# A change to a kernel

A Trainium2 kernel in raw Bass. Each change is traced through the code before it is run; then its result is given, and at the end why.

## The inputs

From the reference program:

~~~python
D_MODEL = 1024
BATCH = 1
SEQ = 1024
DEPTH = 1
D_MIX = D_MODEL
ATT_HEADS = 8
HEAD_DIM = 64
D_ATT = ATT_HEADS * HEAD_DIM
D_CONV = D_MIX - D_ATT
DILATED_PATTERNS = ((128, 1), (512, 4), (2048, 16))
ROPE_THETA = 500000.0
ROT_DIM = HEAD_DIM // 4
CONV_WIDTH = 31
N_MEM = 256
XATT_HEADS = 4
XATT_HEAD_DIM = D_MODEL // XATT_HEADS
D_FF = 4 * D_MODEL
D_IN = 3 * D_ATT + 2 * D_CONV
EPS = 1e-6
NEG_INF = -1e30
GRID_W = 64
N_ATT_HEADS = 8
ATT_HEAD_DIM = 64
D_ATT_2 = N_ATT_HEADS * ATT_HEAD_DIM
WIN_H_MAX = 8
WIN_W = 16
Q_BLOCK_W = 16
KV_BLOCK_W = Q_BLOCK_W + WIN_W
N_COL_BLOCKS = GRID_W // Q_BLOCK_W
D_REC = D_MODEL
N_REC_BLOCKS = 16
REC_BLOCK = D_REC // N_REC_BLOCKS
CONV_W = 4
LRU_C = 8.0
N_DIR = 2
D_FF_2 = 4 * D_MODEL
D_IN_2 = 3 * D_ATT_2 + 2 * D_REC + 2 * D_MODEL
SPLITS = [int(v) for v in np.cumsum([D_ATT_2, D_ATT_2, D_ATT_2, D_REC, D_REC, D_MODEL])]
_drawn_inputs = setup_inputs
def setup_inputs(seed=0):
    out = dict(first_inputs(seed))
    for name, value in second_inputs(seed + 1).items():
        if name != "x":
            out[name + "_2"] = value
    return out
def setup_inputs(seed=0):
    import zlib
    import numpy as np
    out = dict(_drawn_inputs(seed))
    spreads = {}
    factors = {'norm_mix_g': 4.801,
     'conv_ln_g': 3.589,
     'conv_ln_b': 3.203,
     'norm_x_g': 8.0,
     'norm_mem_g': 8.0,
     'norm_mlp_g': 7.876,
     'rpb_2': 56.895,
     'b_rg_a_2': 28.092,
     'b_rg_i_2': 8.0}
    for name, (base, spread) in spreads.items():
        noise = np.random.default_rng([zlib.crc32(name.encode()), seed]).standard_normal(out[name].shape)
        drawn = base * np.exp(spread * noise) if base else spread * noise
        out[name] = __import__('jax').numpy.asarray(drawn.astype(out[name].dtype))
    for name, factor in factors.items():
        out[name] = (out[name] * factor).astype(out[name].dtype)
    return out
~~~

## The kernel

This version passes the check below. Parts that the changes do not touch are left out, as marked.

~~~python
from contextlib import ExitStack, contextmanager
import numpy as np
import concourse.bass as bass
from concourse import mybir
F32 = mybir.dt.float32
F32R = mybir.dt.float32r
ALU = mybir.AluOpType
ACT = mybir.ActivationFunctionType
AX = mybir.AxisListType
P = 128
SEQ = 1024
D = 1024
KB = D // P
# ... lines 14 to 16 left out
DH = 64
# ... lines 18 to 29 left out
ROUNDS = {}
# ... lines 31 to 34 left out
    ROUNDS[_name] = _at
    _at += _n
N_ROUNDS = _at
PARAMS = {}
# ... lines 39 to 43 left out
    PARAMS[_name] = _at
    _at += _n
N_PARAMS = _at
B_Q, B_K, B_V, B_U, B_Y, B_GA, B_GR = 0, 4, 8, 12, 20, 28, 36
# ... lines 48 to 64 left out
    before = [0]
    for st in range(16):
# ... lines 67 to 69 left out
def loop(engine, start, end, per_turn):
    before = {t: t.count for t in per_turn}
    with engine.Fori(start, end) as i:
        for t, n in per_turn.items():
            t.loops.append(i * n - start * n if start else i * n)
        yield i
        for t, n in per_turn.items():
            assert t.count - before[t] == n, (t.sem, "counts per turn:", t.count - before[t], "not", n)
            t.loops.pop()
    for t, n in per_turn.items():
        t.count = before[t] + n * (end - start)
def build(nc, io):
    with ExitStack() as ctx:
# ... lines 83 to 96 left out
        B_hi, B_lo = at("B_hi", o_b, [KB, SEQ], F32R), at("B_lo", o_b + 32768, [KB, SEQ], F32R)
        H = at("H", o_h, [KB, SEQ])
# ... lines 99 to 101 left out
        rstd = at("rstd", o_rstd, [SEQ])
        acc = at("acc", o_acc, [SEQ])
        T = [at(f"t{i}", o_t + i * KIB4, [SEQ]) for i in range(3)]
        par = at("par", o_const, [N_PARAMS])
# ... lines 106 to 133 left out
        RU, RC = T[1], at("RU", o_h, [SEQ])
# ... lines 135 to 148 left out
        names = ("params raw0 raw1 w_split products free0 free1 x_in0 x_in1 "
                 "norm_hi norm_sq norm_lo norm_acc stats std sq2 mean2 std1 "
                 "gate turned roped v_copied conv_done conv_stored mask_in "
                 "staged scores masked probs probs_t copied_t pv attended zeroed "
                 "ln_sum ln_mean ln_centred ln_sq ln_added ln_var ln_std ln_scaled ln_act ln_hi ln_lo "
                 "o_turned o_hi o_lo x_back "
# ... lines 155 to 161 stand in the diff
                 "o2_turned o2_hi o2_lo "
                 "y_ready y_out lam_exp lam_ready b2_free act_chain dve_chain pool_chain").split()
        S = {n: sem(n) for n in names}
        raw_in = [S["raw0"], S["raw1"]]
        free = [S["free0"], S["free1"]]
        def pcol(name, i=0):
            start = i + PARAMS[name]
            return par[:, bass.ds(start, 1)] if not isinstance(start, int) else par[:, start:start + 1]
        def block_of(t, k):
            return t[:, k, :] if isinstance(k, int) else t[:, bass.ds(k, 1), :].rearrange("p a b -> p (a b)")
# ... lines 172 to 177 left out
        def _(sp):
            sp.dma_start(par[:], io["params"]).then_inc(S["params"], 16)
            for t, n in ((ident, "ident"), (ones_d, "ones_d"), (ones_c, "ones_c"), (rot, "rot")):
                sp.dma_start(t[:], io[n]).then_inc(S["params"], 16)
            for i in range(2):
                sp.dma_start(H[:, 4 * i:4 * i + 4, :], io["x"][:, 4 * i:4 * i + 4, :]).then_inc(S[f"x_in{i}"], 16)
            def load(j, s):
                sp.dma_start(raw[:, s].rearrange("p a b -> p (a b)"), io["weights"][j]).then_inc(raw_in[s], 16)
            def rounds(start, end):
                with sp.Fori(start, end) as q:
                    for s in range(2):
                        sp.wait_ge(S["w_split"], 2 * q + s - 1)
                        load(2 * q + s, s)
            for s in range(2):
                load(s, s)
            rounds(1, ROUNDS["rec_in"])
            r0 = ROUNDS["rec_in"]
            for m in range(2):
# ... lines 196 to 200 left out
                sp.dma_start(WG[m][:].rearrange("p a b -> p (a b)"), io["w_gates"][m]).then_inc(S[f"wg{m}"], 16)
            with sp.Fori(1, 4) as i:
                for par_ in range(2):
                    m = 2 * i + par_
                    sp.wait_ge(S["r_gates"], 4 * m - 4)
                    sp.dma_start(WG[par_][:].rearrange("p a b -> p (a b)"), io["w_gates"][m]).then_inc(S[f"wg{par_}"], 16)
# ... lines 207 to 210 left out
            for m in range(KB):
                sp.wait_ge(S["y_ready"], m + 1)
                sp.dma_start(io["y"][:, m, :], H[:, m, :]).then_inc(S["y_out"], 16)
            sp.wait_ge(S["y_out"], 16 * KB)
        @block.gpsimd
        def _(pool):
# ... lines 217 to 251 left out
            pool.wait_ge(S["products"], 2 * (ROUNDS["qkv"] + 6))
# ... lines 253 to 256 left out
            pool.wait_ge(S["r_lo"], KB)
# ... lines 258 to 262 left out
        def _(pe):
            T_products = S["products"]
            def job(q, s, x, kblocks=KB, order=None, ready=None, width=SEQ, turned=False):
                pe.wait_ge(S["w_split"], 2 * q + s + 1)
                if not (isinstance(q, int) and q == 0):
                    pe.wait_ge(free[s], q)
                hi, lo = x
                order = order or list(range(kblocks))
                if turned:
                    for r in range(width // P):
                        for k in order:
                            for i, (a, b) in enumerate(((hi, w_hi), (lo, w_hi), (hi, w_lo))):
                                last = pe.matmul(PJ[s][:, P * r:P * r + P], a[:, k, P * r:P * r + P], b[:, s, k, :],
                                                 start=(k == order[0] and i == 0), stop=(k == order[-1] and i == 2))
                    last.then_inc(T_products, 1)
                    return
                step = min(width, HALF)
                for k in order:
                    if ready and ready[1][k] is not None:
                        pe.wait_ge(ready[0], ready[1][k])
                    for i, (w, b) in enumerate(((w_hi, hi), (w_hi, lo), (w_lo, hi))):
                        for c in range(0, width, step):
                            last = pe.matmul(PJ[s][:, c:c + step], w[:, s, k, :], b[:, k, c:c + step],
                                             start=(k == order[0] and i == 0), stop=(k == order[-1] and i == 2))
                last.then_inc(T_products, 1)
            def rounds(name, n, x0, x1=None, stats=None, **kw):
                q0 = ROUNDS[name] if isinstance(name, str) else name
                x1 = x1 or x0
                job(q0, 0, x0, **kw)
                if stats is not None:
                    stats()
                job(q0, 1, x1, **kw)
                kw.pop("ready", None)
                if n > 1:
                    with pe.Fori(q0 + 1, q0 + n) as q:
                        job(q, 0, x0, **kw)
                        job(q, 1, x1, **kw)
            def norm_stats(n):
                def run():
# ... lines 302 to 306 left out
                    for h in range(2):
                        last = pe.matmul(PX[:, HALF * h:HALF * h + HALF], ones_d[:], acc[:, HALF * h:HALF * h + HALF],
# ... lines 309 to 313 left out
            A, B = (A_hi, A_lo), (B_hi, B_lo)
            pe.wait_ge(S["params"], 80)
            rounds("glu", 4, A, stats=norm_stats(0), ready=norm_ready(0))
            with pe.Fori(0, 2) as mm:
                def turn(i):
                    g = 6 * mm + i
                    pe.wait_ge(free[i % 2], 3 * mm + (ROUNDS["qkv"] + i // 2 + 1))
# ... lines 321 to 333 left out
                for i in range(6):
                    job(3 * mm + (ROUNDS["qkv"] + i // 2), i % 2, A)
                    if i:
                        turn(i - 1)
                turn(5)
                pe.wait_ge(S["v_copied"], 2 * mm + 2)
# ... lines 340 to 347 stand in the diff
                            pe.wait_ge(masked, 16 * m + (st - 1))
                        w = P * tiles[t]
                        for c in range(0, w, HALF):
                            n = min(HALF, w - c)
                            keys = kt[:, bass.ds(m, 1), P * first[t] + c:P * first[t] + c + n].rearrange("p a b -> p (a b)")
                            last = pe.matmul(PJ[h][:, c:c + n], stages[h][:], keys, start=True, stop=True)
                        last.then_inc(scores, 1)
# ... lines 355 to 361 left out
                    def values(st):
                        t, h = st // 2, st % 2
                        pe.wait_ge(copied_t, pb[16] * m + pb[st + 1])
                        if st >= 2:
                            pe.wait_ge(attended, 16 * m + (st - 1))
                        for k in range(tiles[t]):
                            vals = v[:, first[t] + k, bass.ds(2 * DH * m + DH * h, DH)]
# ... lines 369 to 383 stand in the diff
            pe.wait_ge(S["ln_sum"], 1)
            for h in range(2):
                last = pe.matmul(PX[:, HALF * h:HALF * h + HALF], ones_c[:], T[0][:, HALF * h:HALF * h + HALF],
                                 start=True, stop=True)
# ... lines 388 to 402 left out
            ready = list(range(KB))
            ready_sem = S["ln_lo"]
            rounds("w_out", 4, A, ready=(ready_sem, [None] * 4 + [1, 2, 3, 4]))
            q0 = ROUNDS["xq"]
            job(q0, 0, B, ready=norm_ready(1))
            norm_stats(1)()
            job(q0, 1, B)
            job(q0 + 1, 0, B)
            pe.wait_ge(S["m_acc"], 1)
            pe.matmul(PX[:, 1024:1024 + N_MEM], ones_d[:], macc[:], start=True, stop=True).then_inc(S["m_stat"], 1)
            job(q0 + 1, 1, B)
            with pe.Fori(q0 + 2, q0 + 4) as q:
                job(q, 0, B)
                job(q, 1, B)
# ... lines 417 to 420 left out
            pe.wait_ge(free[0], ROUNDS["xo"])
            pe.wait_ge(free[1], ROUNDS["xo"])
            def x_score(i):
                h, t = i // TT, i % TT
                if i >= 2:
                    pe.wait_ge(S["x_exp"], i - 1)
# ... lines 427 to 430 left out
            def x_turn(i):
                pe.wait_ge(S["x_probs"], i + 1)
                if i >= 2:
                    pe.wait_ge(S["x_copied"], i - 1)
# ... lines 435 to 438 left out
            def x_values(g):
                h, c = g // 2, HALF * (g % 2)
                pe.wait_ge(S["x_copied"], 4 * g + 4)
# ... lines 442 to 457 left out
            rounds("xo", 4, B, ready=(S["x_lo"], [4 * (k // 2) + 3 + k % 2 for k in range(KB)]))
            def mlp(name, x, u, n, layer):
                q0 = ROUNDS[name]
                u_ready = lambda c: (S["u_lo"], [8 * c + (32 * layer + k + 1) for k in range(KB)])
                rounds(q0, 4, x, stats=norm_stats(n), ready=norm_ready(n))
                rounds(q0 + 4, 4, u, ready=u_ready(0))
                with pe.Fori(1, FF_CHUNKS) as c:
                    for i in range(4):
                        for s in range(2):
                            job(8 * c + (q0 + i), s, x)
                    for i in range(4):
                        for s in range(2):
                            job(8 * c + (q0 + 4 + i), s, u, ready=u_ready(c) if i == 0 and s == 0 else None)
            mlp("ff", A, B, 2, 0)
            def rec_round(m, slot, first=False):
                q = m + ROUNDS["rec_in"]
                job(q, 0, A, ready=norm_ready(3) if first else None)
                if first:
                    norm_stats(3)()
                job(q, 1, A)
                pe.wait_ge(S["r_conv"], m + 1)
                pe.wait_ge(S[f"wg{slot}"], (m // 2 + 1) * 16 if isinstance(m, int) else wg_value)
                for d in range(2):
                    for g in range(2):
                        if d or not first:
                            pe.wait_ge(S["r_sig"], 4 * m + (2 * d + g - 1))
# ... lines 484 to 487 left out
                        last.then_inc(S["r_gates"], 1)
            rec_round(0, 0, first=True)
            rec_round(1, 1)
            with pe.Fori(1, 4) as i:
# ... lines 492 to 498 stand in the diff
                    if i == 3:
                        pe.wait_ge(S["v2_copied"], 2 * mm + 1)
                    for t in range(TT):
                        last = pe.transpose(PX[:, P * t:P * t + P], T[2][:, P * t:P * t + P], ident[:])
                    last.then_inc(S["v2_turned"], 1)
                for i in range(6):
                    job(3 * mm + (ROUNDS["qkv2"] + i // 2), i % 2, A)
# ... lines 506 to 508 left out
            pe.wait_ge(S["b2_done"], 12)
            attention(K, V, QZ2, P2, PT2, NB_FIRST, NB_TILES,
                      ("staged2", "scores2", "masked2", "probs2", "probs_t2", "copied_t2", "pv2", "attended2"))
            turn_output(S["o2_turned"], S["o2_lo"], S["o2_hi"])
# ... lines 513 to 520 stand in the diff
        @block.scalar
        def _(act):
            chain = Tally(act, S["act_chain"])
            def take_waits():
# ... lines 525 to 531 stand in the diff
            def norm_block(n, m, gain, hi=None):
                if hi is not None:
                    scale = ln1_gain[:, bass.ds(m, 1)] if gain == "ln1_g" else pcol(gain, m)
                    tallies["norm_hi"](act.activation(block_of(hi, m), block_of(H, m), ACT.Copy, scale=scale))
                if not (isinstance(m, int) and n == 0 and m == 0):
                    act.wait_ge(S["norm_acc"], m + 8 * n)
                take_waits()
                if n == 3:
                    tallies["sq2"](act.activation(T[0][:], block_of(H, m), ACT.Square, scale=pcol("final_g", m)))
                    take_waits()
                tallies["norm_sq"](act.activation(T[2][:], block_of(H, m), ACT.Square))
            def norm_std(n):
                act.wait_ge(S["stats"], n + 1)
                tallies["std"](act.activation(rstd[:], PX[:, 0:SEQ], ACT.Sqrt, bias=eps))
            act.wait_ge(S["params"], 80)
            act.wait_ge(S["zeroed"], 1)
            lam = par[:, PARAMS["lam"]:PARAMS["lam"] + 16]
# ... lines 549 to 557 left out
            act.dma_start(cosT[:], io["cos"]).then_inc(S["mask_in"], 16)
            act.dma_start(sinT[:], io["sin"]).then_inc(S["mask_in"], 16)
            with loop(act, 0, 4, {tallies["gate"]: 1}) as i:
                evacuated(i + ROUNDS["glu"], 1)
                tallies["gate"](act.activation(T[1][:], T[0][:], ACT.Sigmoid))
            def store_conv(tile, n):
                act.wait_ge(S["conv_done"], n)
                tallies["conv_stored"](act.activation(block_of(U, tile), cacc[:], ACT.Copy))
# ... lines 566 to 572 left out
            act.dma_start(MK[:], io["dilated_mask"]).then_inc(S["mask_in"], 16)
            def soft_step(m, st, tiles, scale, probs_buf, pt_buf, sems):
                t, h = st // 2, st % 2
                masked, probs_t, pv = (S[n] for n in sems[:3])
                probs, copied_t = tallies[sems[3]], tallies[sems[4]]
                w = P * tiles[t]
                act.wait_ge(masked, 16 * m + (st + 1))
# ... lines 580 to 611 left out
            act.dma_start(H[:], io["x"]).then_inc(S["x_back"], 16)
            q0 = ROUNDS["w_out"]
            act.wait_ge(S["ln_lo"], 4)
            act.dma_start(MT[:].rearrange("p a b -> p (a b)"), io["mem"]).then_inc(S["mem_in"], 16)
            per = {tallies["norm_hi"]: 2, tallies["norm_sq"]: 2}
# ... lines 617 to 628 left out
            with act.Fori(0, 4) as i:
                for s in range(2):
                    wait_job(act, i + ROUNDS["xk"], s)
                    act.activation(block_of(XKT, 2 * i + s), PJ[s][:, 0:N_MEM], ACT.Copy).then_inc(free[s], 1)
            with act.Fori(0, 4) as i:
                for s in range(2):
                    wait_job(act, i + ROUNDS["xv"], s)
                    act.activation(XV[:, :, bass.ds(2 * P * i + P * s, P)],
                                   PJ[s][:, 0:N_MEM].rearrange("p (r c) -> p r c", c=P), ACT.Copy).then_inc(free[s], 1)
            def x_exp(i):
# ... lines 639 to 662 left out
            with loop(act, 0, 4, per) as i:
                for s in range(2):
                    evacuated(i + ROUNDS["xo"], s)
                    norm_block(2, 2 * i + s, "mlp_g", A_hi)
            def mlp(name, u, n, gain, hi, layer):
                q0 = ROUNDS[name]
                norm_std(n)
                def up(c, i, s):
                    evacuated(8 * c + i + q0, s)
                    m = 2 * i + s
                    tallies["u_hi"](act.activation(block_of(u[0], m), T[s][:], ACT.Square))
                    tallies["u_sq"](act.activation(T[s][:], T[s][:], ACT.Square))
                with loop(act, 0, FF_CHUNKS, {tallies["u_hi"]: 8, tallies["u_sq"]: 8}) as c:
                    with loop(act, 0, 4, {tallies["u_hi"]: 2, tallies["u_sq"]: 2}) as i:
                        up(c, i, 0)
                        up(c, i, 1)
                per = {tallies["norm_sq"]: 2}
                if n == 2:
                    per[tallies["sq2"]] = 2
                if hi is not None:
                    per[tallies["norm_hi"]] = 2
                with loop(act, 0, 4, per) as i:
                    for s in range(2):
                        evacuated(i + (q0 + 8 * (FF_CHUNKS - 1) + 4), s)
                        norm_block(n + 1, 2 * i + s, gain, hi)
            mlp("ff", (B_hi, B_lo), 2, "ln1_g", A_hi, 0)
            act.wait_ge(S["norm_acc"], 32)
            act.wait_ge(S["norm_lo"], 32)
            act.dma_start(io["x_spill"], H[:]).then_inc(S["spilled"], 16)
            act.wait_ge(S["mean2"], 1)
            tallies["std"](act.activation(rstd[:], T[0][:], ACT.Sqrt))
            tallies["std1"](act.activation(T[1][:], PX[:, 0:SEQ], ACT.Sqrt, bias=eps))
# ... lines 695 to 705 stand in the diff
                    act.wait_ge(S["r_gates"], 4 * m + (2 * d + 1))
                    tallies["r_sig"](act.activation(R_[d][:], PX[:, 0:SEQ], ACT.Sigmoid, bias=pcol("b_rg_a", m + 8 * d)))
                    act.wait_ge(S["r_gates"], 4 * m + (2 * d + 2))
                    tallies["r_sig"](act.activation(I_[d][:], PX[:, 1024:2048], ACT.Sigmoid, bias=pcol("b_rg_i", m + 8 * d)))
                for d in range(2):
                    chain(act.activation(Z_[d][:], R_[d][:], ACT.Tanh, scale=lru_c[:, bass.ds(m + 8 * d, 1)]))
                for d in range(2):
                    if d:
                        act.wait_ge(S["r_sq"], 2 * m + 1)
                    tallies["r_z"](act.activation(T[2][:], R_[d][:], ACT.Exp, scale=lru_s[:, bass.ds(m + 8 * d, 1)]))
                    tallies["r_z"](act.activation(R_[d][:], R_[d][:], ACT.Exp, scale=lru_e[:, bass.ds(m + 8 * d, 1)]))
                for d in range(2):
                    act.wait_ge(S["r_sq"], 2 * m + (d + 1))
                    tallies["r_root"](act.activation(Z_[d][:], Z_[d][:], ACT.Sqrt))
# ... lines 720 to 732 stand in the diff
            act.activation(small[:, 9:10], small[:, 8:9], ACT.Copy).then_inc(S["b2_free"], 1)
            with loop(act, 0, 2, {tallies["b2_done"]: 6, tallies["v2_copied"]: 2}) as mm:
                for i in range(6):
                    evacuated(3 * mm + (ROUNDS["qkv2"] + i // 2), i % 2)
                    kind, m = i % 3, 2 * mm + i // 3
                    if kind == 0:
                        tallies["b2_done"](act.activation(T[2][:], T[i % 2][:], ACT.Identity, bias=pcol("b_in", m + B_V)))
                    elif kind == 1:
                        tallies["b2_done"](act.activation(block_of(Q, m), T[i % 2][:], ACT.Identity,
                                                          bias=small[:, bass.ds(m + 72, 1)], scale=DH ** -0.5))
                    else:
                        tallies["b2_done"](act.activation(block_of(K, m), T[i % 2][:], ACT.Identity, bias=pcol("b_in", m + B_K)))
# ... lines 745 to 750 stand in the diff
                act.dma_start(BE[h][:].rearrange("p a b -> p (a b)"), io["rel_bias"][h]).then_inc(S["bias_in"], 16)
            with loop(act, 0, 3, {tallies["probs2"]: 16, tallies["copied_t2"]: parts_before(NB_TILES)[16]}) as m:
                for st in range(16):
                    soft_step(m, st, NB_TILES, 1.0, P2, PT2, ("masked2", "probs_t2", "pv2", "probs2", "copied_t2"))
                act.wait_ge(S["masked2"], 16 * m + 16)
                for h in range(2):
                    act.dma_start(BE[h][:].rearrange("p a b -> p (a b)"), io["rel_bias"][2 * m + (2 + h)]).then_inc(S["bias_in"], 16)
            for st in range(16):
                soft_step(3, st, NB_TILES, 1.0, P2, PT2, ("masked2", "probs_t2", "pv2", "probs2", "copied_t2"))
            for m in range(4):
                act.wait_ge(S["o2_turned"], m + 1)
                tallies["o2_hi"](act.activation(B_hi[:, m, :], PJ[m % 2], ACT.Copy))
            def fetch(m, s):
                act.dma_start(T[1 + s][:], block_of(io["mixed_spill"], m)).then_inc(S[f"mixed_in{s}"], 16)
            with loop(act, 0, 4, {tallies["g_sig"]: 2}) as i:
                for s in range(2):
                    m = 2 * i + s
                    fetch(m, s)
                    gate(B_GA, m + ROUNDS["att_out"], m)
# ... lines 770 to 778 stand in the diff
                    norm_block(4, 2 * i + s, "ln2_g", B_hi)
            mlp("ff2", (A_hi, A_lo), 4, None, None, 1)
            norm_std(5)
        @block.vector
        def _(dve):
            chain = Tally(dve, S["dve_chain"])
            ones = ("norm_lo norm_acc roped conv_done masked attended ln_sum ln_centred ln_added ln_scaled ln_lo o_lo "
                    "mean2 m_acc m_norm m_lo x_max x_probs x_lo u_lo r_conv r_sq r_out r_lo att_sum split_lo "
                    "masked2 attended2 o2_lo y_ready lam_ready").split()
            tl = {n: Tally(dve, S[n]) for n in ones}
            def take(q, s, out, in1, op=ALU.mult):
                wait_job(dve, q, s)
                dve.tensor_tensor(out, PJ[s], in1, op).then_inc(free[s], 1)
            def norm_block(n, m, gain, hi=None, lo=None):
                if lo is not None:
                    scale = ln1_gain[:, bass.ds(m, 1)] if gain == "ln1_g" else pcol(gain, m)
                    dve.wait_ge(S["norm_hi"], m + (8 * n + 1))
                    tl["norm_lo"](dve.scalar_tensor_tensor(block_of(lo, m), block_of(H, m), scale,
                                                           f32(block_of(hi, m)), ALU.mult, ALU.subtract))
                if n == 3:
                    dve.wait_ge(S["sq2"], m + 1)
                    chain(dve.tensor_tensor(T[1][:], T[1][:], T[0][:], ALU.add))
                dve.wait_ge(S["norm_sq"], m + (8 * n + 1))
                tl["norm_acc"](dve.tensor_tensor(acc[:], acc[:], T[2][:], ALU.add))
            def norm_std(n):
                dve.wait_ge(S["std"], n + 1)
                chain(dve.reciprocal(rstd[:], rstd[:]))
            def tap(tile, order):
                j = ([MID] + [j for j in range(TAPS) if j != MID])[order]
                w = par[:, bass.ds(tile + (PARAMS["conv_w"] + CONV_BLOCKS * j), 1)]
                u = lambda a, b: U[:, bass.ds(tile, 1), a:b].rearrange("p a b -> p (a b)")
# ... lines 810 to 818 left out
            chain(dve.tensor_scalar(small[:, 72:76], par[:, PARAMS["b_in"]:PARAMS["b_in"] + 4], DH ** -0.5, None, ALU.mult))
            final_g, ln1_g = (par[:, PARAMS[n]:PARAMS[n] + KB] for n in ("final_g", "ln1_g"))
# ... lines 821 to 843 left out
            with loop(dve, 0, 4, {chain: 1}) as i:
# ... lines 845 to 848 left out
                dve.wait_ge(free[0], q + 1)
# ... lines 850 to 869 left out
            def soft_steps(m, first_tiles, tiles, scale, probs_buf, mask, sems, between=None):
                scores, probs_t, pv = (S[n] for n in sems[:3])
                masked, attended = tl[sems[3]], tl[sems[4]]
# ... lines 873 to 895 left out
            with loop(dve, 0, 2, {chain: 64 + 30, tl["masked"]: 32, tl["attended"]: 32, tl["conv_done"]: 1}) as mm:
                for sub in range(2):
# ... lines 898 to 900 left out
                    soft_steps(2 * mm + sub, [0] * TT, [TT] * TT, DH ** -0.5, P1,
                               lambda t, h: MK[:, SEQ - P - P * t:2 * SEQ - P - P * t],
                               ("scores", "probs_t", "pv", "masked", "attended"), between)
                dve.wait_ge(S["conv_stored"], mm + 3)
            chain(dve.tensor_tensor(T[0][:], U[:, 0, :], U[:, 1, :], ALU.add))
            chain(dve.tensor_tensor(T[0][:], T[0][:], U[:, 2, :], ALU.add))
            tl["ln_sum"](dve.tensor_tensor(T[0][:], T[0][:], U[:, 3, :], ALU.add))
            dve.wait_ge(S["ln_mean"], 1)
            for c in range(CONV_BLOCKS):
                tl["ln_centred"](dve.tensor_tensor(U[:, c, :], U[:, c, :], PX[:, 0:SEQ], ALU.subtract))
            dve.wait_ge(S["ln_sq"], 2)
            tl["ln_added"](dve.tensor_tensor(T[0][:], T[1][:], T[2][:], ALU.add))
            for c in (2, 3):
                dve.wait_ge(S["ln_sq"], c + 1)
                tl["ln_added"](dve.tensor_tensor(T[0][:], T[0][:], T[1 + c % 2][:], ALU.add))
            for m in range(4):
                dve.wait_ge(S["o_hi"], m + 1)
                tl["o_lo"](dve.tensor_tensor(A_lo[:, m, :], PJ[m % 2], f32(A_hi[:, m, :]), ALU.subtract))
            dve.wait_ge(S["ln_std"], 1)
            chain(dve.reciprocal(acc[:], acc[:]))
            for c in range(CONV_BLOCKS):
                tl["ln_scaled"](dve.tensor_tensor(U[:, c, :], U[:, c, :], acc[:], ALU.mult))
# ... lines 923 to 929 stand in the diff
                    per[tl["norm_lo"]] = 2
                chain(dve.memset(acc[:], 0.0))
# ... lines 932 to 939 stand in the diff
            residual("w_out", 1, "x_g", B_hi, B_lo)
            norm_std(1)
            q0 = ROUNDS["xq"]
            def xq_round(i):
                for s in range(2):
                    take(q0 + i, s, XQ[:, 2 * i + s, :], rstd[:])
            xq_round(0)
            dve.wait_ge(S["m_sq"], 1)
            tl["m_acc"](dve.tensor_reduce(macc[:], MSQ[:].rearrange("p k t -> p t k"), AX.X, ALU.add))
            xq_round(1)
            dve.wait_ge(S["m_std"], 1)
            chain(dve.reciprocal(mstd[:], mstd[:]))
            for k in range(KB):
                done = tl["m_norm"] if k == KB - 1 else chain
                done(dve.scalar_tensor_tensor(MT[:, k, :], MT[:, k, :], pcol("mem_g", k), mstd[:], ALU.mult, ALU.mult))
            dve.wait_ge(S["m_hi"], 1)
            tl["m_lo"](dve.tensor_tensor(ML[:], MT[:], f32(MH[:]), ALU.subtract))
            xq_round(2)
            xq_round(3)
            def x_norm(i):
                h = i % 2
                dve.wait_ge(S["x_exp"], i + 1)
                chain(dve.reciprocal(rinv[:, h:h + 1], rsum[:, h:h + 1]))
                tl["x_probs"](dve.tensor_scalar(XP[h][:], XP[h][:], rinv[:, h:h + 1], None, ALU.mult))
            def x_out(g):
                for f in range(2):
                    dve.wait_ge(S["x_hi"], 2 * g + f + 1)
                    c, k = HALF * (g % 2), 2 * (g // 2) + f
                    tl["x_lo"](dve.tensor_tensor(B_lo[:, k, c:c + HALF], PX[:, 1024 + HALF * f:1024 + HALF * f + HALF],
                                                 f32(B_hi[:, k, c:c + HALF]), ALU.subtract))
            for i in range(X_HEADS * TT):
# ... lines 971 to 973 left out
                tl["x_max"](dve.tensor_scalar(nmx[:, h:h + 1], mx[:, h:h + 1], -X_DH ** -0.5, None, ALU.mult))
# ... lines 975 to 978 left out
            residual("xo", 2, "mlp_g", A_hi, A_lo)
            def mlp(name, u, n, gain, hi, lo, layer):
                q0 = ROUNDS[name]
                norm_std(n)
                def up(c):
                    with loop(dve, 0, 4, {tl["u_lo"]: 2}) as i:
                        for s in range(2):
                            m = 2 * i + s
                            wait_job(dve, 8 * c + i + q0, s)
                            dve.scalar_tensor_tensor(T[s][:], PJ[s], 0.0, rstd[:], ALU.max, ALU.mult).then_inc(free[s], 1)
                            dve.wait_ge(S["u_sq"], 8 * c + m + (32 * layer + 1))
                            tl["u_lo"](dve.tensor_tensor(block_of(u[1], m), T[s][:], f32(block_of(u[0], m)), ALU.subtract))
                with loop(dve, 0, FF_CHUNKS - 1, {tl["u_lo"]: 8}) as c:
                    up(c)
                    with dve.Fori(0, 4) as i:
                        for s in range(2):
                            take(8 * c + i + (q0 + 4), s, block_of(H, 2 * i + s), block_of(H, 2 * i + s), ALU.add)
                up(FF_CHUNKS - 1)
                residual(q0 + 8 * (FF_CHUNKS - 1) + 4, n + 1, gain, hi, lo)
            mlp("ff", (B_hi, B_lo), 2, "ln1_g", A_hi, A_lo, 0)
            dve.wait_ge(S["stats"], 4)
            chain(dve.tensor_scalar(T[0][:], PX[:, 0:SEQ], EPS, EPS * EPS, ALU.mult, ALU.add))
# ... lines 1001 to 1026 stand in the diff
                    way = slice(None, None, -1 if d else 1)
                    chain(dve.tensor_tensor_scan(Z_[d][:, way], R_[d][:, way], I_[d][:, way], 0.0, ALU.mult, ALU.add))
                chain(dve.tensor_tensor(Z_[0][:], Z_[0][:], Z_[1][:], ALU.add))
                dve.wait_ge(S["r_y"], m + 1)
# ... lines 1031 to 1044 stand in the diff
            dve.wait_ge(S["b2_free"], 1)
            with dve.Fori(0, 2) as mm:
                for i in range(6):
                    if i >= 2:
# ... lines 1049 to 1054 stand in the diff
                if NB_TILES[t] == 5:
                    return BI[h][:].rearrange("p a b -> p (a b)")
                return BE[h][:, d0:d0 + 8, :].rearrange("p a b -> p (a b)")
            with loop(dve, 0, 4, {chain: 4 + 32, tl["masked2"]: 16, tl["attended2"]: 16}) as m:
                dve.wait_ge(S["bias_in"], 32 * m + 32)
                for h in range(2):
                    chain(dve.tensor_tensor(BE[h][:], BE[h][:], CM[:].rearrange("p (a b) -> p a b", a=1).to_broadcast([P, 16, GRID_W]), ALU.add))
                for h in range(2):
                    chain(dve.tensor_tensor(BI[h][:], BE[h][:, 3:3 + NB_ROWS, :], RM[:], ALU.add))
                soft_steps(m, NB_FIRST, NB_TILES, 1.0, P2, nb_mask,
                           ("scores2", "probs_t2", "pv2", "masked2", "attended2"))
            for m in range(4):
                dve.wait_ge(S["o2_hi"], m + 1)
                tl["o2_lo"](dve.tensor_tensor(B_lo[:, m, :], PJ[m % 2], f32(B_hi[:, m, :]), ALU.subtract))
# ... lines 1069 to 1089 stand in the diff
                tl["y_ready"](dve.scalar_tensor_tensor(H[:, m, :], H[:, m, :], pcol("lnf_g", m), rstd[:], ALU.mult, ALU.mult))
    return nc
def dilated_mask():
    dist = np.arange(MASK_W)[None, :] - (SEQ - P) - np.arange(P)[:, None]
# ... lines 1094 to 1120 left out
def tiles_of(w):
    n_in, n_out = w.shape
    return w.reshape(n_in // P, P, n_out // P, P).transpose(2, 1, 0, 3).reshape(n_out // P, P, n_in)
def paired(a, b):
    return np.stack([a, b], 1).reshape(-1, P, D)
def lay_out(i):
    def two(n):
        return i[n][0]
    def ff(up, down):
        u, d = tiles_of(up), down.reshape(FF_CHUNKS, D, D)
        return np.concatenate([part for c in range(FF_CHUNKS) for part in (u[KB * c:KB * c + KB], tiles_of(d[c]))])
    w1, w2 = tiles_of(two("w_in")), tiles_of(two("w_in_2"))
    qkv = lambda w: np.stack([w[8:12], w[0:4], w[4:8]], 1).reshape(-1, P, D)
    att = np.concatenate([tiles_of(two("w_att_o_2")), np.zeros((KB, P, D // 2), np.float32)], 2)
# ... lines 1135 to 1142 stand in the diff
    params = np.concatenate([c.reshape(-1, P) for c in cols]).T
    gates = np.zeros((KB, P, 4, P), np.float32)
    for g, n in enumerate(("w_rg_a_2", "w_rg_i_2")):
        w = i[n][0]
# ... lines 1147 to 1163 left out
def kernel(**inputs):
# ... lines 1165 to 1168 left out
    io = {n: nc.dram_tensor(n, a.shape, F32, kind="ExternalInput").ap() for n, a in arrays.items()}
    io["y"] = nc.dram_tensor("y", (P, KB, SEQ), F32, kind="ExternalOutput").ap()
    for n in ("x_spill", "mixed_spill"):
        io[n] = nc.dram_tensor(n, (P, KB, SEQ), F32, kind="Internal").ap()
    io["std_spill"] = nc.dram_tensor("std_spill", (P, SEQ), F32, kind="Internal").ap()
    build(nc, io)
# ... lines 1175 to 1177 left out
~~~

## The check

Each version is built for the chip and then run in the instruction-level simulator with its race detector on. The run must end, and the outputs must be finite and agree with the reference within bounds. A version can fail by a data race, a semaphore race, a deadlock, NaN or inf, wrong values, a read of memory that it has not written, or a refusal by the build. The simulator fills memory that was never written with NaN and refuses most reads of bytes that still belong to an earlier tile.

## Change 1, to the kernel above

~~~diff
--- before.py
+++ after.py
@@ -155,7 +155,7 @@
                  "mem_in m_sq m_acc m_stat m_std m_norm m_hi m_lo "
                  "x_scores x_max x_exp x_probs x_turned x_copied x_pv x_hi x_lo "
                  "u_hi u_sq u_lo spilled std_out std_in "
-                 "wg0 wg1 r_biased r_conv r_gates r_sig r_z r_sq r_root r_y r_out r_hi r_lo "
+                 "wg0 wg1 r_conv r_gates r_sig r_z r_sq r_root r_y r_out r_hi r_lo "
                  "g_sig mixed_out0 mixed_out1 mixed_in0 mixed_in1 att_sum split_hi split_lo x_back2 "
                  "b2_done v2_turned v2_copied bias_in masks2 "
                  "scores2 masked2 probs2 probs_t2 copied_t2 pv2 attended2 staged2 "
@@ -340,8 +340,8 @@
             def attention(kt, v, stages, probs_buf, pt_buf, first, tiles, sems):
                 staged, scores, masked, probs, probs_t, copied_t, pv, attended = (S[n] for n in sems)
                 pb = parts_before(tiles)
-                with pe.Fori(0, 4) as m:
-                    def score(st):
+                def head_pair(m, more=True):
+                    def score(st, m=m):
                         t, h = st // 2, st % 2
                         pe.wait_ge(staged, 16 * m + (st + 1))
                         if st >= 2:
@@ -369,15 +369,24 @@
                             last = pe.matmul(PX[:, 1024 + HALF * h:1024 + HALF * h + DH], pt_buf[h][:, k, :], vals,
                                              start=(k == 0), stop=(k == tiles[t] - 1))
                         last.then_inc(pv, 1)
-                    score(0)
+                    if isinstance(m, int) and m == 0:
+                        score(0)
                     for st in range(16):
                         if st < 15:
                             score(st + 1)
+                        elif more:
+                            pe.wait_ge(masked, 16 * m + 15)
+                            score(0, m + 1)
                         if st:
                             values(st - 1)
                         turn(st)
                     values(15)
-                    pe.wait_ge(attended, 16 * m + 16)
+                    pe.wait_ge(masked, 16 * m + 16)
+                head_pair(0)
+                with pe.Fori(1, 3) as m:
+                    head_pair(m)
+                head_pair(3, more=False)
+                pe.wait_ge(attended, 64)
             pe.wait_ge(S["roped"], 8)
             attention(K, V, QZ1, P1, PT1, [0] * TT, [TT] * TT,
                       ("staged", "scores", "masked", "probs", "probs_t", "copied_t", "pv", "attended"))
@@ -492,7 +501,12 @@
                 wg_value = 16 * i + 16
                 rec_round(2 * i, 0)
                 rec_round(2 * i + 1, 1)
-            rounds("rec_out", KB, B, A, ready=(S["r_lo"], [k + 1 for k in range(KB)]))
+            q0 = ROUNDS["rec_out"]
+            job(q0, 0, A)
+            job(q0, 1, B, ready=(S["r_lo"], [k + 1 for k in range(KB)]))
+            with pe.Fori(q0 + 1, q0 + KB) as q:
+                job(q, 0, A)
+                job(q, 1, B)
             with pe.Fori(0, 2) as mm:
                 def turn_v(i):
                     pe.wait_ge(S["b2_done"], 6 * mm + (i + 1))
@@ -513,8 +527,8 @@
             q0 = ROUNDS["att_out"]
             pe.wait_ge(S["o2_lo"], 4)
             with pe.Fori(q0, q0 + KB) as q:
-                job(q, 0, B, kblocks=4)
-                job(q, 1, A)
+                job(q, 0, A)
+                job(q, 1, B, kblocks=4)
             rounds("w_out2", 4, A, ready=(S["split_lo"], [k + 1 for k in range(KB)]))
             mlp("ff2", B, A, 4, 1)
             norm_stats(5)()
@@ -525,7 +539,7 @@
                 act.activation(small[:, 10:11], small[:, 8:9], ACT.Copy)
             tallies = {n: Tally(act, S[n]) for n in (
                 "norm_hi norm_sq std sq2 std1 gate v_copied conv_stored probs copied_t ln_sq ln_std ln_act ln_hi o_hi "
-                "m_sq m_std m_hi x_exp x_copied x_hi u_hi u_sq r_biased r_sig r_z r_root r_y r_hi "
+                "m_sq m_std m_hi x_exp x_copied x_hi u_hi u_sq r_sig r_z r_root r_y r_hi "
                 "lam_exp g_sig split_hi v2_copied probs2 copied_t2 o2_hi b2_done").split()}
             def evacuated(q, s):
                 act.wait_ge(free[s], q + 1)
@@ -695,11 +709,9 @@
             act.dma_start(io["std_spill"], T[1][:]).then_inc(S["std_out"], 16)
             act.wait_ge(S["lam_ready"], 1)
             act.wait_ge(S["spilled"], 16)
-            with loop(act, 0, KB, {tallies["r_biased"]: 1, tallies["r_y"]: 1, tallies["r_sig"]: 4, tallies["r_z"]: 4,
+            with loop(act, 0, KB, {tallies["r_y"]: 1, tallies["r_sig"]: 4, tallies["r_z"]: 4,
                                    tallies["r_root"]: 2, tallies["r_hi"]: 1, chain: 2}) as m:
                 q = m + ROUNDS["rec_in"]
-                evacuated(q, 0)
-                tallies["r_biased"](act.activation(RC[:], T[0][:], ACT.Identity, bias=pcol("b_in", m + B_U)))
                 evacuated(q, 1)
                 tallies["r_y"](act.activation(acc[:], T[0][:], ACT.Gelu_apprx_tanh, bias=pcol("b_in", m + B_Y)))
                 for d in range(2):
@@ -720,13 +732,13 @@
                 act.wait_ge(S["r_out"], m + 1)
                 tallies["r_hi"](act.activation(block_of(B_hi, m), Z_[0][:], ACT.Copy))
             def gate(bias_block, q, m):
-                evacuated(q, 1)
+                evacuated(q, 0)
                 tallies["g_sig"](act.activation(T[0][:], T[0][:], ACT.Sigmoid, bias=pcol("b_in", m + bias_block)))
             with loop(act, 0, 4, {tallies["g_sig"]: 2}) as i:
                 for s in range(2):
                     m = 2 * i + s
                     gate(B_GR, m + ROUNDS["rec_out"], m)
-                    evacuated(m + ROUNDS["rec_out"], 0)
+                    evacuated(m + ROUNDS["rec_out"], 1)
                     act.dma_start(block_of(io["mixed_spill"], m), T[1 + s][:]).then_inc(S[f"mixed_out{s}"], 16)
             for s in range(2):
                 act.wait_ge(S[f"mixed_out{s}"], 16 * 4)
@@ -745,6 +757,7 @@
                         act.wait_ge(S["v2_turned"], 2 * mm + (i // 3 + 1))
                         dst = V[:, :, bass.ds(2 * P * mm + P * (i // 3), P)]
                         tallies["v2_copied"](act.activation(dst, PX[:, 0:SEQ].rearrange("p (t c) -> p t c", c=P), ACT.Copy))
+            act.dma_start(acc[:], io["std_spill"]).then_inc(S["std_in"], 16)
             act.dma_start(CM[:], io["col_mask"]).then_inc(S["masks2"], 16)
             act.dma_start(RM[:].rearrange("p a b -> p (a b)"), io["row_mask"]).then_inc(S["masks2"], 16)
             for h in range(2):
@@ -770,9 +783,11 @@
                     act.wait_ge(S["att_sum"], m + 1)
             for k in range(KB):
                 tallies["split_hi"](act.activation(A_hi[:, k, :], H[:, k, :], ACT.Copy))
+                if k:
+                    act.wait_ge(S["split_lo"], k)
+                    act.dma_start(H[:, k - 1, :], io["x_spill"][:, k - 1, :]).then_inc(S["x_back2"], 16)
             act.wait_ge(S["split_lo"], KB)
-            act.dma_start(H[:], io["x_spill"]).then_inc(S["x_back2"], 16)
-            act.dma_start(T[1][:], io["std_spill"]).then_inc(S["std_in"], 16)
+            act.dma_start(H[:, KB - 1, :], io["x_spill"][:, KB - 1, :]).then_inc(S["x_back2"], 16)
             with loop(act, 0, 4, {tallies["norm_hi"]: 2, tallies["norm_sq"]: 2}) as i:
                 for s in range(2):
                     evacuated(i + ROUNDS["w_out2"], s)
@@ -923,7 +938,7 @@
             for c in range(CONV_BLOCKS):
                 dve.wait_ge(S["ln_hi"], c + 1)
                 tl["ln_lo"](dve.tensor_tensor(A_lo[:, 4 + c, :], T[1 + c % 2][:], f32(A_hi[:, 4 + c, :]), ALU.subtract))
-            def residual(name_or_q, n, gain, hi, lo):
+            def residual(name_or_q, n, gain, hi, lo, between_norm=False):
                 q0 = ROUNDS[name_or_q] if isinstance(name_or_q, str) else name_or_q
                 per = {tl["norm_acc"]: 2}
                 if lo is not None:
@@ -932,8 +947,14 @@
                 if n == 3:
                     per[chain] = 2
                     chain(dve.memset(T[1][:], 0.0))
+                if between_norm:
+                    per[chain] = 2
                 with loop(dve, 0, 4, per) as i:
                     for s in range(2):
+                        if between_norm:
+                            dve.wait_ge(S["x_back2"], 32 * i + (16 * s + 16))
+                            h = block_of(H, 2 * i + s)
+                            chain(dve.scalar_tensor_tensor(h, h, pcol("final_g", 2 * i + s), T[1][:], ALU.mult, ALU.mult))
                         take(i + q0, s, block_of(H, 2 * i + s), block_of(H, 2 * i + s), ALU.add)
                         norm_block(n, 2 * i + s, gain, hi, lo)
             dve.wait_ge(S["x_back"], 16)
@@ -1001,26 +1022,29 @@
             tl["mean2"](dve.tensor_tensor(T[0][:], T[0][:], PX[:, 1024:2048], ALU.add))
             norm_std(3)
             dve.wait_ge(S["std_out"], 16)
-            rec_per = {chain: 3 + 2 + 5, tl["r_conv"]: 1, tl["r_sq"]: 2, tl["r_out"]: 1, tl["r_lo"]: 1}
-            with loop(dve, 0, KB, rec_per) as m:
+            def rec_conv(m):
                 q = m + ROUNDS["rec_in"]
-                take(q, 0, T[0][:], rstd[:])
-                dve.wait_ge(S["r_biased"], m + 1)
+                take(q, 0, RC[:], rstd[:])
+                dve.wait_ge(free[0], q + 1)
+                chain(dve.tensor_scalar(RC[:], RC[:], pcol("b_in", m + B_U), None, ALU.add))
                 for j in (2, 0, 1, 3):
-                    w = par[:, bass.ds(m + (PARAMS["rec_conv_w"] + KB * j), 1)]
+                    w = pcol("rec_conv_w", m + KB * j)
                     a, b = max(0, 2 - j), min(SEQ, SEQ + 2 - j)
                     if j == 2:
                         chain(dve.tensor_scalar(RU[:], RC[:], w, pcol("rec_conv_b", m), ALU.mult, ALU.add))
                     else:
                         done = tl["r_conv"] if j == 3 else chain
                         done(dve.scalar_tensor_tensor(RU[:, a:b], RC[:, a + j - 2:b + j - 2], w, RU[:, a:b], ALU.mult, ALU.add))
-                take(q, 1, T[0][:], rstd[:])
+            def rec_block(m, more=True):
+                take(m + ROUNDS["rec_in"], 1, T[0][:], rstd[:])
                 dve.wait_ge(S["r_sig"], 4 * m + 4)
                 for d in range(2):
                     chain(dve.tensor_tensor(I_[d][:], I_[d][:], RU[:], ALU.mult))
                 for d in range(2):
                     dve.wait_ge(S["r_z"], 4 * m + (2 * d + 1))
                     tl["r_sq"](dve.scalar_tensor_tensor(Z_[d][:], T[2][:], 1.0, Z_[d][:], ALU.add, ALU.mult))
+                if more:
+                    rec_conv(m + 1)
                 for d in range(2):
                     dve.wait_ge(S["r_root"], 2 * m + (d + 1))
                     chain(dve.tensor_tensor(I_[d][:], I_[d][:], Z_[d][:], ALU.mult))
@@ -1031,14 +1055,20 @@
                 tl["r_out"](dve.tensor_tensor(Z_[0][:], Z_[0][:], acc[:], ALU.mult))
                 dve.wait_ge(S["r_hi"], m + 1)
                 tl["r_lo"](dve.tensor_tensor(block_of(B_lo, m), Z_[0][:], f32(block_of(B_hi, m)), ALU.subtract))
+            rec_conv(0)
+            rec_per = {chain: 2 + 5 + 4, tl["r_conv"]: 1, tl["r_sq"]: 2, tl["r_out"]: 1, tl["r_lo"]: 1}
+            with loop(dve, 0, KB - 1, rec_per) as m:
+                rec_block(m)
+            rec_block(KB - 1, more=False)
             def gated_rec(i, first):
                 for s in range(2):
                     q = 2 * i + (ROUNDS["rec_out"] + s)
-                    take(q, 1, T[0][:], rstd[:])
+                    take(q, 0, T[0][:], rstd[:])
                     dve.wait_ge(S["g_sig"], 2 * i + (s + 1))
                     if not first:
                         dve.wait_ge(S[f"mixed_out{s}"], 16 * i)
-                    take(q, 0, T[1 + s][:], T[0][:])
+                    take(q, 1, T[1 + s][:], T[0][:])
+                    dve.wait_ge(free[1], q + 1)
             gated_rec(0, True)
             with dve.Fori(1, 4) as i:
                 gated_rec(i, False)
@@ -1049,6 +1079,8 @@
                         dve.wait_ge(S["b2_done"], 6 * mm + (i - 1))
                     take(3 * mm + (ROUNDS["qkv2"] + i // 2), i % 2, T[i % 2][:], rstd[:])
                 dve.wait_ge(S["b2_done"], 6 * mm + 6)
+            dve.wait_ge(S["std_in"], 16)
+            chain(dve.reciprocal(acc[:], acc[:]))
             dve.wait_ge(S["masks2"], 32)
             def nb_mask(t, h):
                 d0 = 2 * NB_FIRST[t] - 2 * t + 7
@@ -1069,21 +1101,17 @@
             with loop(dve, 0, 4, {tl["att_sum"]: 2}) as i:
                 for s in range(2):
                     q = 2 * i + (ROUNDS["att_out"] + s)
-                    take(q, 1, T[0][:], rstd[:])
+                    take(q, 0, T[0][:], rstd[:])
                     dve.wait_ge(S["g_sig"], 2 * i + (KB + s + 1))
-                    take(q, 0, T[0][:], T[0][:])
-                    dve.wait_ge(free[0], q + 1)
+                    take(q, 1, T[0][:], T[0][:])
+                    dve.wait_ge(free[1], q + 1)
                     dve.wait_ge(S[f"mixed_in{s}"], 16 * i + 16)
                     tl["att_sum"](dve.tensor_tensor(block_of(H, 2 * i + s), T[0][:], T[1 + s][:], ALU.add))
             for k in range(KB):
                 dve.wait_ge(S["split_hi"], k + 1)
                 tl["split_lo"](dve.tensor_tensor(A_lo[:, k, :], H[:, k, :], f32(A_hi[:, k, :]), ALU.subtract))
-            dve.wait_ge(S["x_back2"], 16)
-            dve.wait_ge(S["std_in"], 16)
-            chain(dve.reciprocal(T[1][:], T[1][:]))
-            for m in range(KB):
-                chain(dve.scalar_tensor_tensor(H[:, m, :], H[:, m, :], pcol("final_g", m), T[1][:], ALU.mult, ALU.mult))
-            residual("w_out2", 4, "ln2_g", B_hi, B_lo)
+            chain(dve.tensor_copy(T[1][:], acc[:]))
+            residual("w_out2", 4, "ln2_g", B_hi, B_lo, between_norm=True)
             mlp("ff2", (A_hi, A_lo), 4, None, None, None, 1)
             norm_std(5)
             for m in range(KB):
@@ -1135,8 +1163,8 @@
     weights = np.concatenate([
         paired(w1[12:16], w1[16:20]), qkv(w1), tiles_of(two("w_out")), tiles_of(two("w_xq")), tiles_of(two("w_xk")),
         tiles_of(two("w_xv")), tiles_of(two("w_xo")), ff(two("w_up"), two("w_down")),
-        paired(w2[12:20], w2[20:28]), paired(tiles_of(two("w_rec_o_2")), w2[36:44]), qkv(w2),
-        paired(att, w2[28:36]), tiles_of(two("w_out_2")), ff(two("w_ff1_2"), two("w_ff2_2"))])
+        paired(w2[12:20], w2[20:28]), paired(w2[36:44], tiles_of(two("w_rec_o_2"))), qkv(w2),
+        paired(w2[28:36], att), tiles_of(two("w_out_2")), ff(two("w_ff1_2"), two("w_ff2_2"))])
     cols = [i["norm_mix_g"], i["norm_x_g"], i["norm_mem_g"], i["norm_mlp_g"], i["norm_final_g"], i["ln1_g_2"], i["ln2_g_2"], i["lnf_g_2"],
             i["conv_w"], i["conv_b"], i["conv_ln_g"], i["conv_ln_b"], i["b_in_2"], i["conv_w_2"], i["conv_b_2"],
             i["b_rg_a_2"], i["b_rg_i_2"], i["lru_lambda_2"]]
~~~

### Trace

1. The diff, hunk by hunk.
- Names: `r_biased` goes.
- `attention`: the `Fori(0, 4)` becomes `head_pair(0)`, `Fori(1, 3)`, `head_pair(3, more=False)`. `score(0, m + 1)` moves into pair m. The closing wait becomes `masked` 16m+16, with `attended` 64 at the end.
- `rec_out` and `att_out`: slots 0 and 1 swap in PE, ACT, DVE and `paired(...)`.
- ACT: the `RC` bias write is removed. `std_spill` is read back into `acc`. `H` returns in eight DMAs on `x_back2`.
- DVE: `rec_conv` writes `RC` directly and runs one block ahead. `residual` gains `between_norm`, `acc` gets a reciprocal, and `T[1]` gets a copy of it.

2. Does `score(0, m + 1)` overwrite scores still being read? It writes PJ[0] after `pe.wait_ge(masked, 16 * m + 15)`, and step 14 is the last user of PJ[0]. For m=0 that is 15, for m=2 it is 47. Step 1 of the next pair writes PJ[1] after `masked` 16m+16. The scores count runs 16m+17 in order. For m=3, `more=False`, so no 65th score is issued. The staging lines are left out.

3. The old wait on `attended` 16m+16 also protected PX[1024..] for steps 0 and 1, where `values` has no `attended` wait. In pair m+1, `values(0)` follows `score(2)`, which waits `masked` 16(m+1)+1. DVE calls `soft_steps` per pair, so that mask comes after the previous pair's steps in a strict FIFO queue. The inner lines are left out, but the printed order is favourable. Slot 1 follows the same way through `score(3)`.

4. Slot swap. Weights: `paired(w2[36:44], rec_o)` puts the gate in slot 0, and PE runs `job(q0, 0, A)` then `job(q0, 1, B, ready=...)`. DVE takes slot 0 into `T[0]`, ACT's `gate` waits `free[0]`, and DVE takes slot 1 and waits `free[1]`, q+1, before the next write of `T[0]`. `att_out` is matched: slot 1 has `kblocks=4` with `B`, and `att` is second in its pair. Values agree.

5. Counts in the recurrent part. `rec_conv` has one bias op and taps 2, 0, 1 on `chain`, which makes 4, plus one `r_conv`. `rec_block` has 2 + 5. The table says 2 + 5 + 4. Trips: `rec_conv(0)`, then m=0..6 each run `rec_conv(m + 1)`, then `rec_block(7, more=False)`. That gives eight convolutions. `pcol` accepts an int or a register expression.

6. Does `rec_conv(m + 1)` destroy something of block m? `RU` is `T[1]`. Its readers are PE's gate matmuls, finished once `r_sig` 4m+4 is seen, and DVE's `I_ * RU`, already issued and chained. `T[2]` is untouched. ACT reaches block m+1 only after `r_out` m+1, so `R_`, `I_` and `acc` are free by then. PE needs `w_split`, `free[0]` and its gate waits for job (m+1, 0), so no cycle appears.

7. `RC` is `at("RU", o_h, [SEQ])`, and `H` is `at("H", o_h, [KB, SEQ])`. They share their first 4 KiB per partition. Who reads those bytes before the first `rec_conv(0)` write? ACT issues `act.dma_start(io["x_spill"], H[:]).then_inc(S["spilled"], 16)`, a DMA that reads all of `H`. Before the change, ACT wrote `RC` after `act.wait_ge(S["spilled"], 16)`. DVE touched `RC` only by reading it after `r_biased`, so it inherited that wait.

8. After the change, `take(q, 0, RC[:], rstd[:])` is a DVE write. DVE's printed waits beforehand are `stats` 4, those of `norm_std(3)`, `std_out` 16, and the product of round `rec_in` slot 0. None is `spilled`. ACT's wait on `spilled` stands after both DMA issues and after the `std` activations, and nothing DVE has seen comes from behind it. The first increments behind it are `r_y` and `r_sig`, which DVE waits on later.

9. Could `std_out` stand in for `spilled`? Both DMAs are issued by ACT in order. The Trainium skill's DMA page says that completion is not FIFO per issuing engine and names a DMA's own completion semaphore as the ordering an author has. It also says that the semaphore write of an engine lands after that engine's earlier writes. With 128 partitions on both, sixteen engines are used by each, which may make the order real on silicon. The program itself states no edge from `spilled`, and a detector that works by semaphores finds the write of `RC` unordered with the spill's read.

10. Could the PE job carry the edge? Job (rec_in, 0) waits `w_split`, which needs the SP load of that round. `WG` loads follow in the same SP loop, and the lines before them are left out, so a wait on `spilled` ahead of the first weight load cannot be excluded. The printed PE lines show none.

11. `acc` read-back: the DMA is issued after the `b2` loop. `acc`'s last reader is `r_out` of block 7, seen by ACT. DVE waits `std_in` 16, takes the reciprocal, and copies to `T[1]` before `memset(acc)`. In the n=4 loop, squares use `T[2]`, so `T[1]` survives. Whether another attention buffer shares `acc` is left out.

12. `x_back2`: ACT issues block k-1 after `split_lo` k, so the overwrite of `H` is ordered. Eight DMAs then increment one semaphore without ACT waiting on it between them. DVE waits `32 * i + (16 * s + 16)`: 16, 32, and so on up to 128. At the wait for 16, blocks 1 to 7 may be in flight. The Trainium skill's DMA page warns that two DMAs in flight on one semaphore let the later one's engine completions fill the count. The wait for 16 can be met by mixed increments. Only 128 is exact. Some of the kernel's other in-flight pairs (`x_in0/1`, `raw0/1`, `mixed_out0/1`) have separate names. This is a second fault, of the semaphore kind.

13. `between_norm` arithmetic: H * final_g * (1/std) before the add is the old formula per block. `per[chain] = 2` matches two calls per turn.

14. Weighing. Two places rest on DMA completion order: `RC` over the spill of `H`, and the shared `x_back2`. The first stands far earlier in the run, at `rec_conv(0)`, and loses the wait that `r_biased` carried. The forecast is a data race between the spill's read of `H` block 0 and DVE's write of `RC`. If a left-out SP wait orders that, the semaphore race on `x_back2` would be next. A pass would need both to be ordered by the queue.

Verdict before the run: it fails with a data race (chance of passing: 22 in 100).

### Result

The version failed with a semaphore race.

~~~text
SemaphoreRace: DVE (I-16276) waits for semaphore $192 x_back2 >= 16, which can be met by Activation (I-11544) (incremented it to 16) and also by Activation (I-11570) (incremented it to 128): on hardware the wait may pass after either.
~~~

## Trying a fix

Step 12 already found this fault: ACT issues eight reloads on `x_back2` with no wait on it between them, so DVE's wait >= 16 may be met by I-11544, or by others up to I-11570, which reached 128. Each reload must be issued after the earlier ones have fully counted; block-wise return then stays.

~~~diff
--- before.py
+++ after.py
@@ -786,6 +786,9 @@
                 if k:
                     act.wait_ge(S["split_lo"], k)
+                    if k > 1:
+                        act.wait_ge(S["x_back2"], 16 * (k - 1))
                     act.dma_start(H[:, k - 1, :], io["x_spill"][:, k - 1, :]).then_inc(S["x_back2"], 16)
             act.wait_ge(S["split_lo"], KB)
+            act.wait_ge(S["x_back2"], 16 * (KB - 1))
             act.dma_start(H[:, KB - 1, :], io["x_spill"][:, KB - 1, :]).then_inc(S["x_back2"], 16)
             with loop(act, 0, 4, {tallies["norm_hi"]: 2, tallies["norm_sq"]: 2}) as i:
~~~

Reload k+1 is now issued only at count 16k, so its increments come after all that DVE's wait for 16k counted. The total stays 128, and ACT waits only for its own earlier reloads, so no cycle arises. The write of `RC` over the spilled `H` remains: `std_out`, likely on the same sixteen rings, follows the spill's reads there. A hidden fault after the reloads, in the last norm or MLP, is the main risk. Chance of passing: 83 in 100.

The patched version passed the check.

The run confirms that the eight reloads pass once each is issued after the earlier ones have counted; the patched version was not run on a chip. The patch cures the fault and keeps the block-wise return. It gives up the overlap of the reloads, and ACT now stands at these waits before the next `split_hi`. "Each reload must be issued after" is too strong: a semaphore per block, with DVE's waits changed to match, is another place to mend.

## Why change 1 failed

A wait for a count is safe from an increment it did not count when that increment is ordered after the wait, or after the increments that were counted. The reloads had neither order. Before the change one DMA brought back all of `H`, so 16 was the full total. The Trainium skill's DMA page reports stale data from this pattern on trn2, so a run on a chip could go wrong: `scalar_tensor_tensor(h, h, ...)` could scale old bytes.

The trace in hindsight. Step 12 found the real fault. The error lies in the end of step 9 and the ranking in step 14. Step 8 read the printed waits rightly: DVE has none on `spilled`. Step 9 then asserted that a detector finds the accesses unordered, and step 14 ranked that first although step 10 had rightly left the ordering open.

Step 9 had the material for the opposite view: ACT issues both spills over 128 partitions, `std_out` after `spilled`, and DVE waits `std_out` 16. Within one queue of one DMA engine a later packet's write comes after an earlier packet's read. The increments of `std_out` therefore likely follow the spill's reads of `H`, if both DMAs use the same sixteen rings.

The patched version keeps the `RC` write without a new wait and passes, so the checker does not object there; which edge satisfies it is not shown. Step 12's doubt rested on a rule of the DMA page and should have outranked the uncertain one.

To carry over. When one DMA is split into several that share a semaphore, check every wait below the full total: each DMA that the wait does not count must be ordered after the wait, or after the DMAs it counts have counted in full. Several DMAs may be in flight together when the wait counts all of them. Rank such a fault above a missing wait whose order may be carried by a later DMA's semaphore.
